# A change to a kernel

A Trainium2 kernel in raw Bass. Each change is traced through the code before it is run; then its result is given, and at the end why.

## The inputs

From the reference program:

~~~python
D_MODEL = 1024
BATCH = 1
SEQ = 256
DEPTH = 4
GRID_W = 64
CTX_LEN = 256
N_MIXERS = 3
EPS = 1e-6
NEG_INF = -1e30
ROPE_BASE = 10000.0
ADA_STD = 0.02
A_HEADS = 16
A_KV_HEADS = 4
A_HEAD_DIM = 64
A_WINDOW = 128
A_BLOCK = 128
A_WIDTH = A_HEADS * A_HEAD_DIM
A_KV_WIDTH = A_KV_HEADS * A_HEAD_DIM
A_IN = 2 * A_WIDTH + 2 * A_KV_WIDTH
B_HEADS = 8
B_NOPE = 128
B_ROPE = 64
B_VDIM = 128
B_Q_RANK = 256
B_KV_RANK = 128
B_BLOCK = 128
B_WIDTH = B_HEADS * B_VDIM
B_IN = B_Q_RANK + B_KV_RANK + B_ROPE + B_WIDTH
C_HEADS = 4
C_QK_DIM = 128
C_V_DIM = 256
C_QK_WIDTH = C_HEADS * C_QK_DIM
C_WIDTH = C_HEADS * C_V_DIM
C_CONV = 5
C_CHUNK = 128
C_IN = 2 * C_QK_WIDTH + 3 * C_WIDTH + 4 * C_HEADS
F_BIAS = 3.0
DEPTH_2 = 1
HEAD_DIM = 64
NSA_HEADS = 8
NSA_KV_GROUPS = 2
SWA_HEADS = 8
SWA_KV_GROUPS = 2
FOX_HEADS = 8
MIX_WIDTH = 8 * HEAD_DIM
N_BRANCH = 3
Q_BLOCK = 128
CMP_LEN = 32
CMP_STRIDE = 16
CMP_HIDDEN = 256
SLC_LEN = 64
SLC_TOPK = 8
NSA_WINDOW = 256
SWA_WINDOW = 128
def setup_inputs(seed=0):
    out = dict(first_inputs(seed))
    for name, value in second_inputs(seed + 1).items():
        if name != "x":
            out[name + "_2"] = value
    return out
def setup_inputs(seed=0):
    import zlib
    import numpy as np
    out = dict(_drawn_inputs(seed))
    spreads = {}
    factors = {'l0_sink': 8.0,
     'l1_g_qa': 3.462,
     'l3_sink': 8.0,
     'norm_mix_2': 3.319,
     'qk_gain_2': 5.247,
     'cmp_pos_2': 4.487,
     'sinks_2': 22.164,
     'conv_b_2': 6.197,
     'norm_ffn_2': 4.503}
    for name, (base, spread) in spreads.items():
        noise = np.random.default_rng([zlib.crc32(name.encode()), seed]).standard_normal(out[name].shape)
        drawn = base * np.exp(spread * noise) if base else spread * noise
        out[name] = jnp.asarray(drawn.astype(out[name].dtype))
    for name, factor in factors.items():
        out[name] = (out[name] * factor).astype(out[name].dtype)
    return out
~~~

## The kernel

This version passes the check below. Parts that the changes do not touch are left out, as marked.

~~~python
from contextlib import ExitStack
import numpy as np
import concourse.bass as bass
from concourse import mybir
F32 = mybir.dt.float32
ALU = mybir.AluOpType
ACT = mybir.ActivationFunctionType
AX_X = mybir.AxisListType.X
P = 128
D = 1024
DC = D // P
SEQ = 256
# ... lines 13 to 18 stand in the diff
ROWS = 3
SLOTS = 8
PADS = 7
HEAD_LAG = 9
TURN_LAG, OUT_LAG = 2, 3
# ... lines 24 to 32 left out
BUCKETS = 32
MERGED = 3
EARLY = 4
EPS = 1e-6
NEG = -1e30
# ... lines 38 to 47 stand in the diff
    blocks = []
    blocks += [(f"0 ada {i}", BLOCK) for i in range(EARLY)]
    for layer, kind in enumerate(KINDS):
        if kind == "window":
            late = ("ada 4", "ada 5") if layer == 0 else ()
            blocks += [(f"{layer} {n}", BLOCK) for n in late + ("q0", "q1", "kv", "z0")]
            blocks += [(f"{layer + (what == 'ada')} {what}{'' if what == 'z' else ' '}{i}", BLOCK) for what, i in BESIDE_BLOCKS[layer]]
# ... lines 55 to 58 left out
        else:
            blocks += [(f"{layer} gates", DC * 16)]
            blocks += [(f"{layer} {n}", BLOCK) for n in ("qk0", "qk1", "v0", "v1", "o0", "o1", "z0", "z1")]
        if kind != "window":
            blocks += [(f"{layer + 1} ada {i}", BLOCK) for i in range(EARLY)]
        blocks += [(f"{layer} out0", BLOCK), (f"{layer} out1", BLOCK)]
        if layer + 1 < len(KINDS):
            blocks += [(f"{layer + 1} ada {i}", BLOCK) for i in range(EARLY, 6)]
    blocks += [(f"s p{i}", BLOCK) for i in range(7)]
    blocks += [("s small", DC * 32), ("s cmp_k", BLOCK), ("s cmp_v", BLOCK), ("s m0", BLOCK), ("s cmp_w2", 4 * DIM2)]
# ... lines 69 to 80 left out
def group_stages():
    va = lambda n: ("va" * n)[:n]
    out = []
    for layer, kind in enumerate(KINDS):
        last = layer == len(KINDS) - 1
        q_tiles = LT if last else TILES
        if layer == 0:
            out += [("0 ada", "v" * 2 * EARLY)]
        out += [(f"{layer} hT", va(DC))]
        gate = (f"{layer} gate", ("a" if kind == "mlstm" else "v") * (2 if last else 4))
        if kind == "window":
            out += [("0 ada gate", "v" * 4)] if layer == 0 else []
            out += [(f"{layer} qkv", "".join("v" if what in ("q rope", "k rope") else "a" for what, _ in WINDOW_QKV)), gate]
            out += [(f"{layer} z0", "v")]
            for what, i, _ in BESIDE[layer]:
                out += [(f"{layer} z{i}", "v")] if what == "z" else [(f"{layer + 1} ada{2 * i}", "v"), (f"{layer + 1} ada{2 * i + 1}", "v")]
# ... lines 97 to 104 left out
        if kind != "window":
            out += [(f"{layer + 1} ada{i}", "v") for i in range(2 * EARLY)]
        out += [(f"{layer} oT", va(DC)), (f"{layer} y", "v" * 2 * q_tiles)]
        if not last:
            out += [(f"{layer + 1} ada gate", "v" * 4)]
# ... lines 110 to 121 left out
BESIDE_STAGES = [f"{_l + (_w == 'ada')} {_w}{_j}" for _l, _steps in BESIDE.items() for _w, _i, _ in _steps
                 for _j in ((_i,) if _w == "z" else (2 * _i, 2 * _i + 1))] + ["s m"]
BANK_OF, BEFORE, _holder = [], [], {}
for _stage, (_first, _n) in STAGES.items():
    for _g in range(_first, _first + _n):
        _last = BANK_OF[-1] if BANK_OF else -1
        BANK_OF.append((_last + 1) % (2 if _stage in BESIDE_STAGES else BANKS))
        BEFORE.append(_holder.get(BANK_OF[-1]))
        _holder[BANK_OF[-1]] = _g
# ... lines 131 to 149 left out
def build(nc, dram, out):
    with ExitStack() as ctx:
        def sbuf(name, shape):
            return ctx.enter_context(nc.sbuf_tensor(name, shape, F32))
        sems = {}
        def flag(name):
            if name not in sems:
                sems[name] = ctx.enter_context(nc.semaphore(name.replace(" ", "_")))
# ... lines 158 to 164 stand in the diff
        probs = sbuf("probs", [P, ROWS, HALF + 4])
# ... lines 166 to 172 stand in the diff
        power = sbuf("power", [P, 80])
        gates = sbuf("gates_sb", [P, TILES, 16])
        logf = sbuf("logf", [P, TILES, 8])
        gsum = sbuf("gsum", [P, TILES, 8])
        negf = sbuf("negf", [P, TILES, 8])
        table = sbuf("table_sb", [BUCKETS, 16])
        half_gain = sbuf("half_gain", [P, 16])
# ... lines 180 to 192 left out
        qk_tanh = probs[:, :, 0:HALF]
# ... lines 194 to 198 left out
        hT2 = HT[:, 0:2048].rearrange("p (c t) -> p c t", c=DC)
# ... lines 200 to 227 left out
        small = probs.rearrange("p b n -> p (b n)")
        cscore = small[:, 0:240].rearrange("p (t h n) -> p t h n", t=LT, h=HEADS2)
        cbias = small[:, 240:480].rearrange("p (t h n) -> p t h n", t=LT, h=HEADS2)
        cstat = small[:, 480:512].rearrange("p (t s h) -> p t s h", t=LT, s=2)
        gates2 = gates.rearrange("p t n -> p (t n)").rearrange("p (t n) -> p t n", t=LT)
        pcT = spare[0:N_CMP, 1024:2048].rearrange("p (h t) -> p h t", h=HEADS2)
        negc_rows = XN[0:8, 0:2048].rearrange("p (r t) -> p r t", r=8)
# ... lines 235 to 241 stand in the diff
        o_bank = [bank[2], bank[7]]
        ff_banks = [bank[3], bank[4], bank[5], bank[6]]
        scratch = nc.dram_tensor("rev_scratch", (16, 384), F32, kind="Internal").ap()
        made, saved_v, saved_a = flag("made"), flag("saved_by_vector"), flag("saved_by_scalar")
# ... lines 246 to 261 left out
        def rows(t):
            return slice(t * P, (t + 1) * P)
        attention = {}
        for layer in (0, 3):
            units = []
            for half, t in [(half, t) for half in range(2) for t in range(LT if layer == 3 else TILES)]:
                lat = t < LT
                keys = slice(0, 2 * SEQ) if lat else slice(SEQ, 2 * SEQ)
                for h in range(A_HEADS // 2 * half, A_HEADS // 2 * (half + 1)):
                    kv, c = h // 4, 4 * (h // 8) + h % 4
                    at = slice(64 * (kv % 2), 64 * (kv % 2) + 64)
                    cols = slice(A_DIM * h, A_DIM * (h + 1))
                    units.append(dict(
                        scores=[(qT[at, c, rows(t)], kT[at, kv // 2, keys])],
# ... lines 276 to 281 left out
        for t in range(TILES):
            lat = t < LT
            keys = slice(0, 2 * SEQ) if lat else slice(SEQ, 2 * SEQ)
            for h in range(B_HEADS):
                at, cols = slice(64 * (h % 2), 64 * (h % 2) + 64), slice(B_V * h, B_V * (h + 1))
                units.append(dict(
                    scores=[(qT[:, h, rows(t)], kT[:, h, keys]), (q_rope[at, h // 2, rows(t)], k_rope[at, keys])],
# ... lines 289 to 294 left out
        for t in range(LT):
            n = P * (t + 1)
            at_keys = lambda m: m[:, SEQ - n:SEQ]
            for kind in ("selected", "window", "sliding", "forget"):
                for h in range(HEADS2):
                    g = h // 4
                    if kind == "forget":
                        at, qc, kchunk, k0 = slice(64 * (h % 2), 64 * (h % 2) + 64), 8 + h // 2, 12 + h // 2, 512 + 64 * h
                    else:
                        at, qc = slice(64 * g, 64 * g + 64), h % 4 + (4 if kind == "sliding" else 0)
# ... lines 305 to 307 left out
                    scores = [(qkT[at, qc, rows(t)], qkT[at, kchunk, 0:n])]
                    if kind == "forget":
                        scores.append((ones[0:8, :], negc_rows[:, h, 0:n]))
# ... lines 311 to 339 left out
        for layer, kind in enumerate(KINDS):
# ... lines 341 to 350 left out
                    roots[f"{NEXT[layer]} pre {t - 1}"] = (t - 1, t, D)
        roots["s qk"], roots["s kc"] = (0, 76, DIM2), (76, 77, DIM2)
        for t in range(LT):
            roots[f"s ffn {t}"] = (t, t + 1, D)
# ... lines 355 to 361 stand in the diff
            if i >= 2 * EARLY:
                return STAGES[f"{layer} ada gate"][0] + i - 2 * EARLY
            return STAGES[f"{layer} ada{i}"][0] if layer else STAGES["0 ada"][0] + FIRST_ORDER.index(i)
        def z_group(layer, i):
            return STAGES[f"{layer} z{i}"][0] if KINDS[layer] == "window" else STAGES[f"{layer} z"][0] + i
        merge_beside, merge_saves, rest = {}, {}, DC * (12 - MERGED)
        for p in range(rest):
            step = (len(attention["2"]) - 2) * p // rest
            merge_beside.setdefault(step, []).append((MERGED + p // DC, p % DC))
            if p % DC == DC - 1:
                merge_saves[step + 1] = MERGED + p // DC
        def beside(layer):
            products, turns, tanhs, z_saves, ada_saves, step = {}, {}, {}, {}, {}, 0
            for what, i, per_step in BESIDE[layer]:
                for at in range(0, DC, per_step):
                    products[step] = (what, i, range(at, at + per_step))
                    step += 1
                if what == "z":
# ... lines 380 to 386 stand in the diff
            z_before[layer] = y_before[layer] = total
            total += 2 * (LT if layer == 3 else TILES)
        def rank_gain(i):
            return vcol("g_qa")[:, i:i + 1] if i < 2 else vcol("g_kva")
# ... lines 391 to 397 left out
        def turned_pair(gain):
            return lambda i, ps: [(hT2[:, 4 * (i % 2) + j, rows(i // 2)], ps[:, rows(j)],
# ... lines 400 to 408 left out
        def _(pe):
            mm = nc.tensor.matmul
            def begin(g):
                assert g == groups_begun[0], (g, groups_begun, [n for n, (b, k) in STAGES.items() if b <= g < b + k])
                groups_begun[0] += 1
                if BEFORE[g] is not None:
                    by_v, by_a = saved_counts(BEFORE[g] + 1)
                    if owner(BEFORE[g], "v"):
                        pe.wait_ge(saved_v, by_v)
                    else:
                        pe.wait_ge(saved_a, by_a)
                return bank[BANK_OF[g]]
# ... lines 421 to 424 left out
            def project(g, pairs, out=None, stop_inc=True):
                ps = begin(g)
                dst = ps[0:pairs[0][0].shape[1], 0:pairs[0][1].shape[1]]
                for k, (a, b) in enumerate(pairs):
                    last = mm(dst, a, b, start=(k == 0), stop=(k == len(pairs) - 1))
                return last.then_inc(made, 1)
            def weights_done():
                block_free_at.append(groups_begun[0])
            def turn_group(g, sources):
                ps = begin(g)
                at = 0
                for src in sources:
                    k, m = src.shape
                    last = nc.tensor.transpose(ps[0:m, at:at + k], src, ident[0:k, 0:k])
                    at += k
                last.then_inc(made, 1)
            def by_chunk(w, width, a, b):
                return lambda k: w[:, k * width + a:k * width + b]
            def token_major(groups, name, src, tiles, chunks=DC, width=HALF, a=0, b=HALF):
                w = by_chunk(weights(name), width, a, b)
                for g, t in zip(groups, tiles):
                    last = project(g, [(src[:, k, rows(t)], w(k)) for k in range(chunks)])
                return last
            def feature_major(groups, w, src, firsts, width=HALF, chunks=DC, n=2 * SEQ):
# ... lines 449 to 451 left out
            def modulation_products(layer, i, chunks):
                g = modulation_group(layer, 2 * i)
                if chunks[0] == 0:
                    begin(g)
                w = ring[:, 0, :] if (layer, i) == (0, 0) else weights(f"{layer} ada {i}")
# ... lines 457 to 471 stand in the diff
                    modulation_turn(layer + 1, turns[i])
                if i in products:
                    what, j, chunks = products[i]
                    if what == "z":
# ... lines 476 to 481 left out
            def z_products(layer, tiles, i, chunks):
                g = z_group(layer, i)
                if chunks[0] == 0:
                    begin(g)
                w = weights(f"{layer} z{i // tiles}")
                for k in chunks:
                    last = mm(bank[BANK_OF[g]][:, :], hT[:, k, rows(i % tiles)], w[:, k * HALF:(k + 1) * HALF],
                              start=(k == 0), stop=(k == DC - 1))
                if chunks[-1] == DC - 1:
                    last.then_inc(made, 1)
                    if i % tiles == tiles - 1:
                        weights_done()
            def merge_products(j, g, chunks):
                if chunks[0] == 0:
                    begin(g)
                w = weights(f"s m{j // 2}")
                for k in chunks:
                    last = mm(bank[BANK_OF[g]][:, :], hT2[:, k, rows(j % 2)], w[:, k * HALF:(k + 1) * HALF],
                              start=(k == 0), stop=(k == DC - 1))
                if chunks[-1] == DC - 1:
                    last.then_inc(made, 1)
                    if j % 2:
                        weights_done()
            def merge_group(j):
                merge_products(j, STAGES[f"s m{j}"][0], range(DC))
            def modulation_blocks(layer, which):
                for i in which:
                    modulation_products(layer, i, range(DC))
                    modulation_turn(layer, i)
            def gate_groups(layer):
                for i, g in enumerate(groups_of(f"{layer} gate")):
                    pe.wait_ge(flag("diagonals"), sum(2 if l == 3 else 4 for l in range(layer)) + i + 1)
                    project(g, [(ones, diag[:, i // 2, i % 2, :])])
            def turn_x(stage, value, tiles):
                pe.wait_ge(flag("normed"), value)
                for c, g in enumerate(groups_of(stage)):
                    turn_group(g, [xn[:, t, rows(c)] for t in range(tiles)])
                wait_saved(pe, stage)
            def turn_pair(stage, before):
                for i, g in enumerate(groups_of(stage)):
                    pe.wait_ge(flag("normed"), before + i // 2 + 1)
                    turn_group(g, [xn[:, i // 2, rows(4 * (i % 2) + j)] for j in range(4)])
                wait_saved(pe, stage)
            def rope_groups(stage, raw_stage, sources):
                wait_saved(pe, raw_stage)
                for g, src in zip(groups_of(stage), sources):
                    project(g, [(turn, src)])
            def attend(key):
                units, u0 = attention[key], first_unit[key]
                n, groups_before = len(units), groups_begun[0]
                def scores(i):
# ... lines 533 to 535 left out
                    for k, (a, b) in enumerate(q["scores"]):
                        last = mm(score_bank[u % 2][:, 0:q["n"]], a, b, start=(k == 0), stop=(k == len(q["scores"]) - 1))
                    last.then_inc(scores_made, 1)
                def turn_rows(i):
# ... lines 540 to 543 left out
                    for s in range(q["n"] // P):
                        last = nc.tensor.transpose(turned_bank[u % 2][:, rows(s)], probs[:, u % ROWS, rows(s)], ident)
                    last.then_inc(turned_made, 1)
                def outputs(i):
# ... lines 548 to 552 left out
                    for s, val in enumerate(q["values"]):
                        last = mm(o_bank[u % 2][:, 0:w], probs_t[:, u % 2, rows(s)], val,
# ... lines 555 to 574 left out
            def mlstm():
                n, groups_before = len(decay), groups_begun[0]
                def scores(i):
                    q, pair = decay[i], i // 2
                    if pair >= 2:
                        pe.wait_ge(d_prod, 2 * pair - 2)
                    first = q["first"]
                    mm(score_bank[pair % 2][:, 0:2 * SEQ - first], qT[:, q["h"], rows(q["t"])],
                       qT[:, 4 + q["h"], first:2 * SEQ], start=True, stop=True).then_inc(d_scores, 1)
                def turn_rows(i):
# ... lines 585 to 588 left out
                    for j, s in enumerate(q["seen"]):
                        at = P * s - q["a"]
                        last = nc.tensor.transpose(turned_bank[i % 2][:, rows(j)], probs[:, i % ROWS, at:at + P], ident)
                    last.then_inc(d_turned, 1)
                def outputs(i):
# ... lines 594 to 597 left out
                    for j, s in enumerate(q["seen"]):
                        last = mm(o_bank[i % 2][:, 0:C_V], probs_t[:, i % 2, rows(j)], v[:, s, C_V * q["h"]:C_V * (q["h"] + 1)],
# ... lines 600 to 612 left out
            def output_projection(layer, tiles):
                for c, g in enumerate(groups_of(f"{layer} oT")):
                    if KINDS[layer] == "mlstm":
                        pe.wait_ge(flag("heads_normed"), C_HEADS * (TILES - 1) + c * P // C_V + 1)
                    turn_group(g, [o[:, t, rows(c)] for t in range(tiles)])
# ... lines 618 to 627 left out
            pe.wait_ge(flag("cond_ready"), 1)
# ... lines 629 to 635 left out
            for layer, kind in enumerate(KINDS):
# ... lines 637 to 686 left out
                else:
# ... lines 688 to 712 left out
                    last.then_inc(made, 1)
# ... lines 714 to 733 left out
            project(g, [(w[:, 32 * k:32 * k + 32], hT2[:, k, :]) for k in range(DC)])
            weights_done()
            pe.wait_ge(saved_v, V_UPTO[g + 1])
            turn_group(g + 1, [small_logits[:, rows(t)] for t in range(LT)])
            for i, g in enumerate(groups_of("s zT")):
                c0 = 1024 if i == 0 else 384
                turn_group(g, [vv[:, t, c0:c0 + P] for t in range(LT)])
            pe.wait_ge(flag("hot_in"), 16)
            for t, g in enumerate(groups_of("s biasc")):
                ps = begin(g)
                for j in range(N_CMP):
                    last = mm(ps[:, 8 * j:8 * j + 8], cmp_hot[:, j, rows(t)], table[:, 0:8], start=True, stop=True)
                last.then_inc(made, 1)
# ... lines 747 to 754 left out
            for i, g in enumerate(groups_of("s hidT")):
                turn_group(g, [hid[:, i, rows(k)] for k in range(2)])
            merge_group(1)
            wait_saved(pe, "s hidT")
            ps = begin(STAGES["s cmp"][0])
            w = weights("s cmp_w2")[:, 0:4 * DIM2].rearrange("p (w k d) -> p w k d", w=2, k=2)
            for k in range(2):
                mm(ps[0:30, 0:DIM2], hidT[:, 0, k, :], w[:, 0, k, :], start=(k == 0), stop=(k == 1))
            for g in range(2):
                for k in range(2):
                    last = mm(ps[0:N_CMP, DIM2 * (g + 1):DIM2 * (g + 2)], hidT[:, 1, k, N_CMP * g:N_CMP * (g + 1)],
                              w[:, 1, k, :], start=(k == 0), stop=(k == 1))
            last.then_inc(made, 1)
            weights_done()
            ps = begin(STAGES["s cum"][0])
            pe.wait_ge(flag("logf_ready"), 2)
            mm(ps[:, 0:8], upto, logf[:, 0, :], start=True, stop=True)
            mm(ps[:, 8:16], ones, logf[:, 0, :], start=True, stop=False)
            mm(ps[:, 8:16], upto, logf[:, 1, :], start=False, stop=True).then_inc(made, 1)
            pe.wait_ge(flag("mirror_in"), 16)
            for i, g in enumerate(groups_of("s bias")):
                project(g, [(mirror, bias_mirror[:, 2 * i:2 * i + 2, :].rearrange("p h j -> p (h j)"))])
            pe.wait_ge(flag("kc_ready"), 1)
            turn_group(STAGES["s cmpT"][0], [kc])
            wait_saved(pe, "s cum")
            turn_group(STAGES["s cumT"][0], [gsum[:, t, :] for t in range(LT)])
            pe.wait_ge(flag("qk_normed"), LT)
            for i, g in enumerate(groups_of("s qkT")):
                turn_group(g, [qk[:, t, rows(c)] for c in range(2 * i, min(2 * i + 2, 19)) for t in range(LT)])
            wait_saved(pe, "s qkT")
            for i, g in enumerate(groups_of("s sc")):
                ps = begin(g)
                at = slice(64 * (i % 2), 64 * (i % 2) + 64)
                for h in range(4):
                    last = mm(ps[:, N_CMP * h:N_CMP * (h + 1)], qkT[at, h, rows(i // 2)], kcT[at, :], start=True, stop=True)
                last.then_inc(made, 1)
            merge_group(2)
            pe.wait_ge(flag("g_rows_ready"), 2)
            for i, g in enumerate(groups_of("s pT")):
                t = i // 2
                pe.wait_ge(flag("cprobs_ready"), t + 1)
                turn_group(g, [cscore[:, t, 4 * (i % 2) + j, :] for j in range(4)])
                if i % 2:
                    wait_saved(pe, "s pT", i + 1)
                    ps = bank[7]
                    if t:
                        pe.wait_ge(flag("oc_saved"), t)
                    for h in range(HEADS2):
                        last = mm(ps[:, DIM2 * h:DIM2 * (h + 1)], pcT[:, h, :], vc[:, h // 4, :], start=True, stop=True)
# ... lines 804 to 807 left out
            for i, g in enumerate(groups_of("s oT")):
                turn_group(g, [o2[:, i // 2, t, P * (2 * (i % 2) + j):P * (2 * (i % 2) + j + 1)] for j in range(2) for t in range(LT)])
            wait_saved(pe, "s oT")
            groups = list(groups_of("s branch"))
            for m in range(3):
                w = weights(f"s branch{m}")
                for half in range(2):
                    for t in range(LT):
                        last = project(groups[4 * m + 2 * half + t],
                                       [(o2T[:, 4 * m + k, rows(t)], w[:, D * k + HALF * half:D * k + HALF * (half + 1)])
# ... lines 818 to 821 left out
            for i, g in enumerate(groups_of("s yT")):
                turn_group(g, [merged[:, t, rows(c)] for c in (2 * i, 2 * i + 1) for t in range(LT)])
# ... lines 824 to 829 left out
            for f, g in enumerate(groups_of("s ff")):
                w = weights(f"s ff{f // 2}")
                ps = begin(g)
                for part in range(2):
                    for k in range(DC):
                        a = k * HALF + SEQ * part + P * (f % 2)
                        last = mm(ps[:, SEQ * part:SEQ * (part + 1)], w[:, a:a + P], hT2[:, k, :],
                                  start=(k == 0), stop=(k == DC - 1))
                last.then_inc(made, 1)
# ... lines 839 to 841 left out
            for f in range(FFC):
                w = weights(f"s down{f // 4}")
                for t in range(LT):
                    for half in range(2):
                        a = D * (f % 4) + HALF * half
                        last = mm(ff_banks[2 * t + half][:, :], act[:, f, rows(t)], w[:, a:a + HALF],
# ... lines 848 to 851 left out
        def _(dve):
# ... lines 853 to 855 left out
            def step(ins):
# ... lines 857 to 860 left out
            def wait_made(g):
                dve.wait_ge(made, g + 1)
                return bank[BANK_OF[g]]
# ... lines 864 to 872 left out
                            last = vec_op.tensor_scalar(dst, src, by, None, ALU.mult)
                        else:
                            last = vec_op.tensor_scalar(dst, src, by, plus, ALU.mult, ALU.add)
                    last.then_inc(saved_v, 1)
# ... lines 877 to 883 stand in the diff
                                         vcol(f"{layer} b_ada")[:, at].unsqueeze(2).broadcast_to([P, 4, 2]), ALU.add)\
                        .then_inc(saved_v, 1)
            def beside_step(layer, i):
                z_saves, ada_saves = beside(layer)[3:5]
# ... lines 888 to 898 left out
            def gate_diagonals(layer):
                dve.wait_ge(saved_v, V_UPTO[STAGES[f"{layer} ada gate"][0] + 4])
                dve.wait_ge(made, STAGES[f"{layer} hT"][0] + DC)
                step(vec_op.tensor_tensor(mod[:, 16:24, :], mod[:, 16:24, :],
                                          vcol(f"{layer} g_post").unsqueeze(2).broadcast_to([P, 8, 2]), ALU.mult))
                settle()
                for i, g in enumerate(groups_of(f"{layer} gate")):
                    for j in range(4):
                        c = 16 + 4 * (i % 2) + j
                        last = vec_op.tensor_scalar(diag[:, i // 2, i % 2, rows(j)], ident, mod[:, c, i // 2:i // 2 + 1],
# ... lines 909 to 922 left out
            def rope(groups, targets):
                for i, (g, dst) in enumerate(zip(groups, targets)):
                    ps = wait_made(g)
                    tmp = probs[:, i % 2, 0:SEQ]
                    vec_op.tensor_tensor(tmp, ps[:, 0:SEQ], sin, ALU.mult)
                    step(vec_op.tensor_tensor(dst, dst, cos, ALU.mult))
# ... lines 929 to 936 left out
            def attend(key):
                units, u0 = attention[key], first_unit[key]
                n = len(units)
                def row_maximum(i):
# ... lines 941 to 944 left out
                    if q["sink"] is not None:
                        vec_op.tensor_copy(probs[:, u % ROWS, q["n"]:q["n"] + 1], q["sink"])
                    step(vec_op.tensor_tensor_reduce(
                        probs[:, u % ROWS, 0:q["n"]], score_bank[u % 2][:, 0:q["n"]], q["mask"], 1.0,
# ... lines 949 to 952 left out
                def save_output(i):
                    u, q, s = u0 + i, units[i], (u0 + i) % SLOTS
                    dve.wait_ge(probs_made, u + 1)
                    step(vec_op.reciprocal(stat[:, 3, s:s + 1], stat[:, 2, s:s + 1]))
                    if q["factor"] is not None:
                        settle()
                        step(vec_op.tensor_tensor(stat[:, 3, s:s + 1], stat[:, 3, s:s + 1], q["factor"], ALU.mult))
# ... lines 960 to 983 left out
            def mlstm(layer):
# ... lines 985 to 992 left out
                step(last)
# ... lines 994 to 998 left out
                for c in range(8):
# ... lines 1000 to 1002 left out
                    step(vec_op.tensor_scalar(dst, pad[:, :, 0:SEQ], w(0), None, ALU.mult))
                    for j in range(1, C_TAPS):
                        settle()
                        last = vec_op.scalar_tensor_tensor(dst, pad[:, :, j:j + SEQ], w(j), dst, ALU.mult, ALU.add)
                        if j < C_TAPS - 1:
                            step(last)
# ... lines 1009 to 1015 left out
                step(vec_op.tensor_scalar(negf[:, :, :], cum, -1.0, None, ALU.mult))
# ... lines 1017 to 1032 left out
                def row_maximum(i):
# ... lines 1034 to 1039 left out
                    step(vec_op.tensor_tensor_reduce(
                        probs[:, i % ROWS, 0:width], grow[:, 4 * q["d"] + q["h"], q["a"]:q["b"]], q["mask"], 1.0, LOWEST,
# ... lines 1042 to 1044 left out
                def product(i):
# ... lines 1046 to 1049 left out
                    vec_op.tensor_tensor_reduce(
                        probs[:, i % ROWS, 0:width], score_bank[i // 2 % 2][:, q["a"] - q["first"]:q["b"] - q["first"]], probs[:, i % ROWS, 0:width],
                        0.25 * float(C_QK) ** -0.5, 0.0, ALU.mult, ALU.add, stat[:, 2, s:s + 1]).then_inc(d_prod, 1)
                def save_output(i):
                    q, s = decay[i], i % SLOTS
                    dve.wait_ge(d_prod, i + 1)
                    step(vec_op.scalar_tensor_tensor(stat[:, 3, s:s + 1], stat[:, 2, s:s + 1], -1.0, stat[:, 4, s:s + 1],
                                                     ALU.mult, ALU.max))
                    settle()
                    step(vec_op.tensor_tensor(stat[:, 3, s:s + 1], stat[:, 3, s:s + 1], stat[:, 2, s:s + 1], ALU.max))
                    settle()
                    step(vec_op.reciprocal(stat[:, 3, s:s + 1], stat[:, 3, s:s + 1]))
# ... lines 1062 to 1073 left out
                def normalise_head(j):
                    t, h = j // C_HEADS, j % C_HEADS
                    dve.wait_ge(flag("roots_done"), root_at[f"{layer} head {j}"])
                    cols = slice(C_V * h, C_V * (h + 1))
# ... lines 1078 to 1097 left out
            def residual(layer, tiles):
# ... lines 1099 to 1104 left out
                for i in range(n):
# ... lines 1106 to 1108 left out
                    cols = slice(HALF * half, HALF * (half + 1))
# ... lines 1110 to 1118 left out
                    save_modulation(layer + 1, 2 * EARLY + 1)
                normalise(f"{NEXT[layer]} pre", tiles - 1)
                if layer < 3:
                    save_modulation(layer + 1, 2 * EARLY + 2)
                    save_modulation(layer + 1, 2 * EARLY + 3)
# ... lines 1124 to 1130 stand in the diff
                    for i in FIRST_ORDER[:-3]:
                        save_modulation(0, i)
                    dve.wait_ge(flag("x_in"), 32)
                    for t in range(TILES):
# ... lines 1135 to 1203 left out
            step(vec_op.tensor_tensor(gsum[:, 0:LT, :], gates2[:, :, 24:32],
# ... lines 1205 to 1231 left out
            step(vec_op.tensor_scalar(gates2[:, :, 0:24], gates2[:, :, 0:24], 0.5, 0.5, ALU.mult, ALU.add))
# ... lines 1233 to 1260 left out
            for t in range(LT):
# ... lines 1262 to 1268 left out
                step(vec_op.tensor_tensor(cscore[:, t], cscore[:, t], seen, ALU.add))
                settle()
                step(vec_op.tensor_reduce(cstat[:, t, 0, :], cscore[:, t], AX_X, ALU.max))
# ... lines 1272 to 1284 left out
            for t in range(LT):
# ... lines 1286 to 1294 left out
                vec_op.tensor_tensor(o2[:, 0, t, :].rearrange("p (h d) -> p h d", d=DIM2),
                                     bank[7][:, :].rearrange("p (h d) -> p h d", d=DIM2), g0, ALU.mult).then_inc(flag("oc_saved"), 1)
# ... lines 1297 to 1342 left out
        def _(sc):
            act_op = nc.scalar.activation
            def wait_made(g):
                sc.wait_ge(made, g + 1)
# ... lines 1347 to 1412 left out
            def mlstm(layer):
# ... lines 1414 to 1442 left out
                def exponentials(i):
# ... lines 1444 to 1446 left out
                    act_op(probs[:, i % ROWS, 0:width], probs[:, i % ROWS, 0:width], ACT.Exp, bias=stat[:, 1, s:s + 1])
# ... lines 1448 to 1486 left out
            act_op(mod[:, 0:8, :], cond[:, :, :], ACT.Tanh, scale=0.5).then_inc(flag("cond_tanh"), 1)
# ... lines 1488 to 1565 left out
        def _(pool):
            steps = flag("gpsimd_step")
            taken = [0]
            def step(ins):
                taken[0] += 1
                ins.then_inc(steps, 1)
                pool.wait_ge(steps, taken[0])
            def root(name):
                a, b, features = roots[name]
                step(nc.gpsimd.tensor_scalar(rstd[:, a:b], sq[:, a:b], 1.0 / features, EPS, ALU.mult, ALU.add))
# ... lines 1576 to 1581 stand in the diff
            def root_of_x(name):
                squares[0] += 1
                pool.wait_ge(flag("squares_made"), squares[0])
                root(name)
            for t in range(TILES):
                root_of_x(f"0 pre {t}")
            for layer, kind in enumerate(KINDS):
                if layer == 3:
                    pool.wait_ge(made, STAGES["3 hT"][0] + DC)
# ... lines 1591 to 1605 left out
                for t in range(tiles + 1):
                    if t < tiles:
                        pool.wait_ge(flag("y_squared"), y_before[layer] + tiles + t + 1)
                        step(nc.gpsimd.tensor_tensor(sq[:, 4 + 2 * t:5 + 2 * t], sq[:, 4 + 2 * t:5 + 2 * t],
# ... lines 1610 to 1626 left out
        def _(sp):
            sp.dma_start(cond[:, :, :], dram["cond"]).then_inc(flag("cond_in"), 16)
            for i, (_, used) in enumerate(BLOCKS):
                if i >= RING:
                    if i - RING < len(block_free_at):
                        sp.wait_ge(made, block_free_at[i - RING])
# ... lines 1633 to 1639 left out
                if i == 0:
                    sp.dma_start(consts[:, :], dram["consts"]).then_inc(flag("constants_in"), 16)
# ... lines 1642 to 1648 left out
            for t in range(LT):
                sp.wait_ge(flag("out_ready"), t + 1)
                sp.dma_start(out[0, rows(t), :], x[:, t, :]).then_inc(flag("out_written"), 16)
            sp.wait_ge(flag("out_written"), 16 * LT)
def columns_of(v):
    return np.asarray(v).reshape(-1, P).T
# ... lines 1655 to 1659 left out
def lay_out_weights(w):
    out = {}
    for layer, kind in enumerate(KINDS):
        g = lambda n: np.asarray(w[f"l{layer}_{n}"])
        for i in range(6):
            out[f"{layer} ada {i}"] = block_of(g("w_ada")[:, i * HALF:(i + 1) * HALF])
# ... lines 1666 to 1673 left out
        elif kind == "latent":
            kpe = w_in[:, 384:448]
            out[f"{layer} down"] = block_of(np.concatenate([w_in[:, :384], kpe, kpe], axis=1))
            out[f"{layer} z0"], out[f"{layer} z1"] = block_of(w_in[:, 448:960]), block_of(w_in[:, 960:])
            uq = g("w_uq").reshape(B_QR, B_HEADS, B_NOPE + B_ROPE)
            uq = np.concatenate([uq[:, :, :B_NOPE].reshape(B_QR, -1), uq[:, :, B_NOPE:].reshape(B_QR, -1)], axis=1)
            out[f"{layer} uq"] = block_of(uq)
            ukv = g("w_ukv").reshape(B_KVR, B_HEADS, B_NOPE + B_V)
            out[f"{layer} ukv"] = np.concatenate(
                [ukv[:, :, :B_NOPE].reshape(B_KVR, -1), ukv[:, :, B_NOPE:].reshape(B_KVR, -1)], axis=1)
# ... lines 1684 to 1695 left out
    join = lambda *n: np.concatenate([cols[x] for x in n], axis=1)
# ... lines 1697 to 1703 left out
    out["s cmp_w2"] = np.concatenate([block_of(np.asarray(w["cmp_w2_2"])[0, i]) for i in range(2)], axis=1)
# ... lines 1705 to 1709 left out
    for i in range(FFC // 2):
        at = slice(2 * P * i, 2 * P * (i + 1))
        out[f"s ff{i}"] = block_of(np.concatenate([gate[:, at], up[:, at]], axis=1))
    for i in range((FFC + 3) // 4):
        out[f"s down{i}"] = block_of(down[HALF * i:HALF * (i + 1)])
    stream = np.zeros((len(BLOCKS), P, BLOCK), np.float32)
# ... lines 1716 to 1719 left out
def lay_out_vectors(w):
    out = {}
    for layer in range(len(KINDS)):
# ... lines 1723 to 1731 left out
    out["gain"] = np.concatenate([gain, gain], axis=1).T
# ... lines 1733 to 1737 left out
    token = np.arange(SEQ)
    ends = np.arange(N_CMP) * CMP_STRIDE + CMP_LEN - 1
    mask = np.where(token[:, None] >= ends[None], 0.0, NEG).astype(np.float32)
    out["cmp_mask"] = mask.reshape(LT, P, N_CMP).transpose(1, 0, 2).reshape(P, -1)
    out["cmp_any"] = (token >= ends[0]).astype(np.float32).reshape(LT, P).T
    return np.ascontiguousarray(np.concatenate([out[n] for n in VECTORS], axis=1), dtype=np.float32)
def shape_constants():
    eye = np.eye(P, dtype=np.float32)
    turn = np.zeros((P, P), np.float32)
    for m in range(P):
        turn[m ^ 1, m] = -1.0 if m % 2 == 0 else 1.0
    ones = np.ones((P, P), np.float32)
    upto, since = np.triu(ones), np.tril(ones)
    mirror = np.ascontiguousarray(eye[::-1])
    token = np.arange(SEQ)
    n_freq = A_DIM // 4
    inv = (np.float32(10000.0) ** (-np.arange(n_freq, dtype=np.float32) / n_freq)).astype(np.float32)
# ... lines 1755 to 1761 stand in the diff
        masks[0, :, t, :SEQ] = np.where(np.abs(t * P + q - k) <= 128, 0.0, NEG)
    masks[0, :, 3, :SEQ] = np.where(P + q >= k, 0.0, NEG)
    for t in range(LT):
        masks[1, :, t, :SEQ] = np.where(k <= t * P + q, 0.0, NEG)
        masks[1, :, 2 + t, :SEQ] = np.where(k >= t * P + q, 0.0, NEG)
    d = np.arange(SEQ)
    ratio = (np.log(np.maximum(d, 1).astype(np.float32) / np.float32(16)) / np.float32(np.log(128 / 16))).astype(np.float32)
    bucket = np.where(d < 16, d, np.minimum(16 + (ratio * 16).astype(np.int32), BUCKETS - 1))
    reach = SEQ - 1 - np.arange(384)
    rev = ((bucket[np.maximum(reach, 0)][None] == np.arange(BUCKETS)[:, None]) & (reach >= 0)[None]).astype(np.float32)
    rev_mask = np.zeros((2 * HEADS2, 384), np.float32)
    rev_mask[:, reach < 0] = NEG
    rev_mask[HEADS2:, reach >= 128] = NEG
    ends = np.arange(N_CMP) * CMP_STRIDE + CMP_LEN - 1
    dist = token[None, :] - ends[:, None]
    cmp_hot = ((bucket[np.maximum(dist, 0)][None] == np.arange(BUCKETS)[:, None, None]) & (dist >= 0)[None])
    cmp_hot = cmp_hot.astype(np.float32).reshape(BUCKETS, N_CMP * SEQ)
    return {"consts": consts.astype(np.float32), "masks": masks.reshape(2, P, 4 * HALF), "rev_hot": rev,
            "rev_mask": rev_mask, "cmp_hot": cmp_hot}
def kernel(**inputs):
# ... lines 1782 to 1788 left out
    pair = np.stack([np.asarray(inputs["c"])[0], np.asarray(inputs["c_ctx"])])
    arrays["cond"] = pair.reshape(2, DC, P).transpose(2, 1, 0)
# ... lines 1791 to 1798 left out
~~~

## The check

Each version is built for the chip and then run in the instruction-level simulator with its race detector on. The run must end, and the outputs must be finite and agree with the reference within bounds. A version can fail by a data race, a semaphore race, a deadlock, NaN or inf, wrong values, a read of memory that it has not written, or a refusal by the build. The simulator fills memory that was never written with NaN and refuses most reads of bytes that still belong to an earlier tile. The race detector takes semaphore waits and drains, with what follows from them, as order. Queue order serves between TensorE's matmuls and transposes, except in the row-tile case below; on another engine it does not order a compute instruction's write after an earlier compute instruction's read, whatever the distance. It also counts as data races, when nothing orders them, two engines on one PSUM bank and 32-partition quadrant, reads included; two matmuls from different row tiles of one tiling mode into one bank and quadrant; and two Pool instructions in which different Q7 cores both read or both write the same 16 partitions, the cores being counted from each operand's start partition. A wait on an engine's compute instruction covers its earlier compute instructions. Most reads of SBUF or PSUM bytes last written under another tensor's name are refused, padding included.

## Change 1, to the kernel above

~~~diff
--- before.py
+++ after.py
@@ -13,6 +13,7 @@
 LT = SEQ // P
 TILES = 2 * LT
 HALF = 512
+STRIP = 32
 BLOCK = DC * HALF
 RING = 3
 BANKS = 4
@@ -38,10 +39,10 @@
 LOWEST = -3.0e38
 KINDS = ("window", "latent", "mlstm", "window")
 NEXT = (1, 2, 3, "s")
-BESIDE = {0: [("z", 1, 2), ("z", 2, 2), ("z", 3, 2), ("ada", 0, 2), ("ada", 1, 2), ("z", 4, 2), ("z", 5, 2),
-              ("z", 6, 2), ("z", 7, 2), ("ada", 2, 1), ("ada", 3, 1)],
-          1: [("ada", 0, 1), ("ada", 1, 1), ("ada", 2, 2), ("ada", 3, 2)],
-          2: [("ada", 0, 1), ("ada", 1, 1), ("ada", 2, 2), ("ada", 3, 2)],
+BESIDE = {0: [("z", 1, 2), ("z", 2, 2), ("z", 3, 2), ("ada", 0, 8), ("ada", 1, 8), ("z", 4, 2), ("z", 5, 2),
+              ("z", 6, 2), ("z", 7, 2), ("ada", 2, 8), ("ada", 3, 8)],
+          1: [("ada", 0, 8), ("ada", 1, 8), ("ada", 2, 8), ("ada", 3, 8)],
+          2: [("ada", 0, 8), ("ada", 1, 8), ("ada", 2, 8), ("ada", 3, 8)],
           3: [("z", 1, 1), ("z", 2, 1), ("z", 3, 1)]}
 BESIDE_BLOCKS = {0: [("ada", 0), ("ada", 1), ("z", 1), ("ada", 2), ("ada", 3)], 3: [("z", 1)]}
 def weight_blocks():
@@ -158,7 +159,7 @@
             return sems[name]
         ring = sbuf("ring", [P, RING, BLOCK])
         arena = sbuf("arena", [P, 8 * 4096])
-        consts = sbuf("consts_sb", [P, 6 * P + 2 * SEQ])
+        consts = sbuf("consts_sb", [P, 6 * P + 2 * SEQ + 2])
         masks = sbuf("masks_sb", [P, 4, HALF])
         vec = sbuf("vec", [P, N_VECTORS])
         gate_rows = sbuf("gate_rows", [P, 2, D])
@@ -166,7 +167,8 @@
         probs_t = sbuf("probs_t", [P, 2, HALF])
         cond = sbuf("cond_sb", [P, DC, 2])
         mod = sbuf("mod", [P, 24, 2])
-        mod_row = sbuf("mod_row", [2, HALF])
+        mod_row = sbuf("mod_row", [P, HALF])
+        cond_strip = sbuf("cond_strip", [P, DC, STRIP])
         stat = sbuf("stat", [P, 5, SLOTS])
         sq = sbuf("sq", [P, 80])
         rstd = sbuf("rstd", [P, 80])
@@ -235,7 +237,8 @@
         negcT = probs_t[0:8, 0, 0:SEQ]
         cst = lambda i: consts[:, P * i:P * (i + 1)]
         ident, turn, ones, upto, since, mirror = (cst(i) for i in range(6))
-        cos, sin = consts[:, 6 * P:6 * P + SEQ], consts[:, 6 * P + SEQ:]
+        cos, sin = consts[:, 6 * P:6 * P + SEQ], consts[:, 6 * P + SEQ:6 * P + 2 * SEQ]
+        row_sums = consts[:, 6 * P + 2 * SEQ:]
         vcol = lambda name: vec[:, VECTORS[name][0]:VECTORS[name][0] + VECTORS[name][1]]
         bank = [ctx.enter_context(nc.psum_tensor(f"bank{i}", [P, HALF], F32)) for i in range(8)]
         score_bank, turned_bank = [bank[4], bank[5]], [bank[3], bank[6]]
@@ -355,7 +358,7 @@
         root_at = {name: i + 1 for i, name in enumerate(roots)}
         x_before = [0, 4, 8, 12]
         def row_buffer(layer, i):
-            return probs[0:2, 0, 0:HALF] if layer == 0 and i % 2 else mod_row
+            return probs[:, 0, 0:HALF] if layer == 0 and i % 2 else mod_row
         def group_of_qkv(layer, what, c):
             return STAGES[f"{layer} qkv"][0] + WINDOW_QKV.index((what, c))
         def modulation_group(layer, i):
@@ -380,7 +383,7 @@
                     tanhs[step], z_saves[step + 1] = i, i
                 else:
                     ada_saves[step], turns[step + 1], ada_saves[step + 2] = 2 * i, i, 2 * i + 1
-                    step += 1
+                    step += 2
             return products, turns, tanhs, z_saves, ada_saves
         z_before, y_before, total = {}, {}, 0
         for layer in range(len(KINDS)):
@@ -457,15 +460,19 @@
                 for k in chunks:
                     if (layer, i) == (0, 0) and k % (DC // 2) == 0:
                         pe.wait_ge(flag("first_half_in") if k == 0 else weights_in[0], 16)
-                    last = mm(bank[BANK_OF[g]][0:2, :], cond[:, k, :], w[:, k * HALF:(k + 1) * HALF],
-                              start=(k == 0), stop=(k == DC - 1))
+                    strip = slice(STRIP * (k % 4), STRIP * (k % 4 + 1))
+                    last = mm(bank[BANK_OF[g]][strip, :], cond_strip[:, k, :], w[:, k * HALF:(k + 1) * HALF],
+                              start=(k < 4), stop=(k >= 4), tile_position=(0, strip.start))
                 if chunks[-1] == DC - 1:
                     last.then_inc(made, 1)
                     weights_done()
             def modulation_turn(layer, i):
                 g = modulation_group(layer, 2 * i + 1)
                 pe.wait_ge(saved_v, V_UPTO[modulation_group(layer, 2 * i) + 1])
-                turn_group(g, [row_buffer(layer, i)[:, rows(j)] for j in range(4)])
+                ps = begin(g)
+                for j in range(4):
+                    last = mm(ps[:, 2 * j:2 * j + 2], row_buffer(layer, i)[:, rows(j)], row_sums, start=True, stop=True)
+                last.then_inc(made, 1)
             def beside_step(layer, i):
                 products, turns = beside(layer)[0:2]
                 if i in turns:
@@ -877,7 +884,7 @@
             def save_modulation(layer, i):
                 ps = wait_made(modulation_group(layer, i))
                 if i % 2 == 0:
-                    vec_op.tensor_copy(row_buffer(layer, i // 2)[:, :], ps[0:2, :]).then_inc(saved_v, 1)
+                    vec_op.tensor_copy(row_buffer(layer, i // 2)[:, :], ps[:, :]).then_inc(saved_v, 1)
                 else:
                     at = slice(4 * (i // 2), 4 * (i // 2) + 4)
                     vec_op.tensor_tensor(mod[:, at, :], ps[:, 0:8].rearrange("p (j r) -> p j r", r=2),
@@ -1124,7 +1131,8 @@
             dve.wait_ge(flag("cond_tanh"), 1)
             step(vec_op.scalar_tensor_tensor(cond[:, :, :], mod[:, 0:8, :], 1.0, cond[:, :, :], ALU.add, ALU.mult))
             settle()
-            vec_op.tensor_scalar(cond[:, :, :], cond[:, :, :], 0.5, None, ALU.mult).then_inc(flag("cond_ready"), 1)
+            dve.wait_ge(flag("strip_cleared"), 1)
+            vec_op.tensor_scalar(cond_strip[:, :, 0:2], cond[:, :, :], 0.5, None, ALU.mult).then_inc(flag("cond_ready"), 1)
             for layer, kind in enumerate(KINDS):
                 tiles = LT if layer == 3 else TILES
                 if layer == 0:
@@ -1576,6 +1584,7 @@
                 nc.gpsimd.tensor_tensor(rstd[:, a:b], rstd[:, a:b], power[:, a:b], ALU.pow).then_inc(flag("roots_done"), 1)
             def load_masks(which):
                 pool.dma_start(masks[:, :, :].rearrange("p s k -> p (s k)"), dram["masks"][which]).then_inc(flag("masks_in"), 16)
+            nc.gpsimd.memset(cond_strip[:, :, :], 0.0).then_inc(flag("strip_cleared"), 1)
             step(nc.gpsimd.memset(power[:, :], -0.5))
             step(nc.gpsimd.memset(sq[:, 76:80], 0.0))
             squares = [0]
@@ -1755,7 +1764,9 @@
     ang = np.concatenate([(token // 64).astype(np.float32)[:, None] * inv,
                           (token % 64).astype(np.float32)[:, None] * inv], axis=1)
     pair = (np.arange(P) % A_DIM) // 2
-    consts = np.concatenate([eye, turn, ones, upto, since, mirror, np.cos(ang).T[pair], np.sin(ang).T[pair]], axis=1)
+    row_sums = (np.arange(P)[:, None] % STRIP == np.arange(2)[None]).astype(np.float32)
+    consts = np.concatenate([eye, turn, ones, upto, since, mirror, np.cos(ang).T[pair], np.sin(ang).T[pair], row_sums],
+                            axis=1)
     q, k = np.arange(P)[:, None], token[None, :]
     masks = np.zeros((2, P, 4, HALF), np.float32)
     for t in range(LT):
~~~

### Trace

1. The hunks in order.
 - `STRIP = 32` is added.
 - `BESIDE`: every "ada" entry takes `per_step` 8, so one step holds all 8 chunks.
 - `consts` gains 2 columns; `mod_row` goes from [2, 512] to [128, 512]; `cond_strip` [128, 8, 32] is new.
 - `sin` gets an explicit end; `row_sums` names the last two columns.
 - `row_buffer` returns all partitions of `probs[:, 0, 0:HALF]`.
 - `beside`: `step += 2` after an ada.
 - PE products write four 32-partition strips with `tile_position`; the turn becomes four matmuls against `row_sums`.
 - DVE copies `ps[:, :]`; it waits on the new semaphore `strip_cleared` and writes `cond_strip[:, :, 0:2]`.
 - Pool clears `cond_strip`; the host adds `row_sums` to `consts`.

2. Space. A [2, 512] tensor already reserved 2048 bytes on every partition, so `mod_row` adds nothing. `cond_strip` adds 8*32*4 = 1024 bytes, `consts` 8. The printed allocations, without `vec`, come to 49152 + 131072 + 5128 + 8192 + 8192 + 6192 + 4096 + 64 + 192 + 2048 + 1024 + 160 + 960 + 256 + 384 + 64 + 64 = 217240 bytes. That leaves 12136 below 229376. The passing version already stands above 208 KiB (216208), so that figure is not the limit in force. `N_VECTORS` and lines 180 to 192 are left out, so the total cannot be closed; growth of about 1 KiB gives no sign of overflow.

3. Is `cond_strip` written before PE reads it? Pool issues `nc.gpsimd.memset(cond_strip[:, :, :], 0.0).then_inc(flag("strip_cleared"), 1)` with no wait in front. DVE does `dve.wait_ge(flag("strip_cleared"), 1)` and then writes columns 0:2, so the overlapping writes are ordered. PE does `pe.wait_ge(flag("cond_ready"), 1)`, which follows the DVE write and, through DVE's wait, the memset. Columns 2:32 are zeros, never NaN. The semaphore has one increment and one wait value. The next Pool memset touches `power`, starting at partition 0 as well, so the cores match. DVE reads `cond` after `settle()`, which follows the in-place `step`. The later `cond` no longer holds the factor 0.5; the only printed matmul reader now reads the strip. Closed.

4. Arithmetic of the strips. k=0: strip 0:32, start; k=3: strip 96:128, start; k=4: strip 0:32, accumulate, stop; k=7: strip 96:128, stop. Strip q holds chunks q and q+4 in its rows 0 and 1, zeros in rows 2..31. Could the start of k=1 wipe the open group of k=0? The Trainium skill's PSUM page limits the clearing to the bank times the written quadrants; M = 32 at 32q is exactly one quadrant, so four open groups live side by side. Every partition of the bank is written, so `ps[:, :]` reads no stale data.

5. Legality of the tile. lhsT is [128, 32] from partition 0, the moving operand [128, 512], the output [32, 512] at 0/32/64/96. The Trainium skill's TensorE page puts the column tile at the output's start partition, so (0, 32q) matches, and 512 fp32 fill one bank. The row tile is 0 in all eight, so the row-tile collision does not arise; different column tiles may use one bank in different partitions. Whether the builder infers the tile size is not printed; the operand shapes determine it.

6. Does `last.then_inc(made, 1)` on k=7 cover k=4..6? Matmuls complete in program order on that page, and the check's queue order on TensorE serves here. Closed. For (0, 0) the waits still fall at k=0 and k=4, and each chunk reads its own half of the ring.

7. The turn. `row_sums` has ones where p % 32 equals 0 or 1. With lhsT = `row_buffer[:, rows(j)]` [128, 128], `ps[m, 2j+r]` is the sum over four strips of feature 128j+m for row r. DVE reads `ps[:, 0:8]` as "p (j r)" with r=2: the same layout as the old transposes. Each j is a single start-and-stop matmul, and a later start clears bits, not the earlier columns' data. `row_sums` arrives with the single `consts` DMA that brings `ident`, which the old turn read; the exact PE wait is in lines left out, but it serves the same bytes transfer. Host width 6*128 + 2*256 + 2 agrees with the tensor.

8. The schedule, layer 0: z1 at steps 0-3, z2 at 4-7, z3 at 8-11; `tanhs[12]`, `z_saves[13]`. ada 0 product at 12, save at 13, turn at 14, odd save at 15. Then step = 13 + 2 = 15: ada 1 product at 15, save 16, turn 17, save 18. z4 starts at 18. Do dictionary keys collide? ada_saves are 13, 15, 16, 18: distinct. With `step += 1` they would have been 13, 15, 15; the 2 prevents it. z4..z7 take 18-33, ada 2 is at 34, 35, 36, 37, ada 3 at 37, 38, 39, 40. Layer 0 has 2*4*8 = 64 units, so all fit. Layers 1 and 2 use products 0, 3, 6, 9 and end at save 12.

9. Group order on PE: at one step `turns` runs ahead of `products`. Order 12 (ada0 even), 14 (odd), 15 (next even) follows `STAGES`, so the assertion in `begin` holds.

10. Could PE and DVE block each other? Product at X-1, save at X, turn at X+1 and save at X+2 are the former lags. Bank waits: the turn at 14 needs z3 saved, on DVE at step 13, the same distance as its own wait for the even save. The product at 15 needs ada 0 even, saved at 13; the turn at 17 needs ada 0 odd, saved at 15. No wait looks to a later DVE step than the turn always did. Ring waits only look back to earlier blocks: `block_free_at` is appended after the group's increment, and the block order is untouched.

11. At DVE step 13 both z3 and ada 0 even are now saved; earlier they fell on different steps. Is z first? `saved_v` counts follow `STAGES` order, z3 before ada0. Lines 888 to 898 are left out; only the unpacking `z_saves, ada_saves` shows. With ada first, the turn's threshold would still need both increments, so its data would be there; begin's wait for z3 has the lower threshold and could be met early, but the turn's following wait is after `begin` and before the first matmul? No: `pe.wait_ge(saved_v, V_UPTO[...even] + ...)` stands before `begin`.

12. Correction to step 11: the printed turn waits for `V_UPTO[modulation_group(layer, 2 * i) + 1]`, the count through the even group, before `begin(g)`. That count includes z3 and the even save, so either order of the two saves leaves the turn safe. z7 with ada 2 at step 35 is the same case.

13. Reuse of `mod_row`: ada 1's even save at step 16 waits `made` past its own group, issued after the turn at 14, so the turn's reads are over. For `probs[:, 0]`, the instructions are the same with more partitions; `rope` and `qk_tanh` span all partitions and already met rows 0:2, so their orders cover the rest.

14. No fault was found. The riskiest access is the full-bank DVE read of four interleaved accumulation strips, closed by `last.then_inc(made, 1)` on k=7 with one quadrant per strip. Left open are the unseen allocations and the builder's handling of `tile_position`. The forecast is a pass.

Verdict before the run: it passes the check (chance of passing: 85 in 100).

### Result

The version passed the check.

## Why change 1 passed

A near version deadlocked:

~~~text
DeadlockException: Deadlock detected!
simulate(): machine quiescent with 19 timeline(s) still parked — deadlock:
  core 0 I-10073: parked on SemWait { wait: SyncWait { sync_type: semaphore, id: 110, ant_name: Some("turned_made"), wait_mode: sem_ge_imm, wait_value: Some(15), wait_reg: None }, receive_overhead_ns: 4 }
  core 0 I-11780: parked on SemWait { wait: SyncWait { sync_type: semaphore, id: 152, ant_name: Some("y_squared"), wait_mode: sem_ge_imm, wait_value: Some(5), wait_reg: None }, receive_overhead_ns: 35 }
[cut]
~~~

From that version to this one:

~~~diff
--- before.py
+++ after.py
@@ -384,5 +384,5 @@
                 else:
                     ada_saves[step], turns[step + 1], ada_saves[step + 2] = 2 * i, i, 2 * i + 1
-                    step += 1
+                    step += 2
             return products, turns, tanhs, z_saves, ada_saves
         z_before, y_before, total = {}, {}, 0
~~~

The schedule of modulation saves could most easily have broken. With `("ada", 0, 8)` a product takes one step, and `step += 2` keeps the dictionary keys apart. In layer 0, ada 0 has its product at 12, saves at 13 and 15, turn at 14. ada 1 follows at 15, with saves at 16 and 18 and its turn at 17.

With `step += 1`, ada 1's product falls at 14. Its even save then takes key 15 and overwrites `ada_saves[15] = 1`, so one odd save is never issued. `saved_v` stays one short, and the turn of ada 1 at step 16 waits for ever in `pe.wait_ge(saved_v, V_UPTO[modulation_group(layer, 2 * i) + 1])`. Before the change, four or eight product steps per ada block separated the keys.

The message fits. Pool's `y_squared` value 5 is `y_before[layer] + tiles + t + 1` for layer 0 at t = 0. `turned_made` at 15 is likely the wait for unit 14, which `TURN_LAG` of 2 puts at step 16. The PE wait itself is not in the printed part, so naming it is likely only.

The deciding rule comes from the code: a dictionary holds one save per step, and every save must count. The strips hold because each start clears one quadrant of the bank, as the PSUM page states.

The trace in hindsight. The forecast was right. Step 8 decided it: it listed keys 13, 15, 16, 18 and said that with `step += 1` they would be 13, 15, 15, which is the collision of the near version. Step 7 left the first PE wait for the constants to unseen lines. Step 12 covered the unseen order of two saves in one DVE step. Step 13 closed the wider `probs` rows by assuming that the orders already there cover the other partitions. Step 2 could not total the space. The result settles these doubts for the simulator, along with the builder's handling of `tile_position`; a run on a chip was not run.

To carry over. When a step-keyed schedule is compressed so that an item takes fewer steps, list the keys of two neighbouring items and check that no later assignment overwrites an earlier one, because a lost save leaves a counted semaphore short.
